# A change to a kernel

A Trainium2 kernel in raw Bass. Each change is traced through the code before it is run; then its result is given, and at the end why.

## The inputs

From the reference program:

~~~python
D_MODEL = 1024
BATCH = 1
SEQ = 256
DEPTH = 2
N_MIXERS = 2
N_RG_LAYERS = (DEPTH + 1) // 2
N_NSA_LAYERS = DEPTH // 2
RMS_EPS = 1e-6
D_FF = 4 * D_MODEL
D_RNN = D_MODEL
RG_BLOCKS = 4
RG_BLOCK_W = D_RNN // RG_BLOCKS
CONV_W = 4
RG_C = 8.0
N_HEADS = 16
HEAD_DIM = D_MODEL // N_HEADS
N_KV_GROUPS = 4
HEADS_PER_GROUP = N_HEADS // N_KV_GROUPS
CMP_LEN = 32
CMP_STRIDE = 16
CMP_RATIO = CMP_LEN // CMP_STRIDE
SLC_LEN = 64
N_SELECT = 16
WINDOW = 512
Q_BLOCK = 128
Q_COLS = N_HEADS * HEAD_DIM
KV_COLS = N_KV_GROUPS * HEAD_DIM
GATE_COLS = 3 * N_HEADS
NSA_IN_COLS = Q_COLS + 6 * KV_COLS + GATE_COLS
ALIBI_MAX = 8.0
NEG_INF = -1e30
FORCE_BONUS = 1e4
CHUNK = 64
N_A = DEPTH // 2
N_B = DEPTH - N_A
ALPHA = (2.0 * DEPTH) ** 0.25
BETA = (8.0 * DEPTH) ** -0.25
A_HEAD_DIM = 64
A_HEADS = D_MODEL // A_HEAD_DIM
LORA_W = 64
LORA_A = 64
LORA_G = 128
GN_EPS = 64e-5
B_HEAD_DIM = 64
B_HEADS = D_MODEL // (2 * B_HEAD_DIM)
SUBLN_EPS = 1e-5
REL_BUCKETS = 32
REL_MAX_DIST = 128
def setup_inputs(seed=0):
    out = dict(first_inputs(seed))
    for name, value in second_inputs(seed + 1).items():
        if name != "x":
            out[name + "_2"] = value
    return out
def setup_inputs(seed=0):
    import zlib
    import numpy as np
    out = dict(_drawn_inputs(seed))
    spreads = {}
    factors = {'norm_mix': 4.052,
     'norm_final': 2.861,
     'rg_b_a': 8.0,
     'rg_b_x': 8.0,
     'nsa_b_gate': 51.377,
     'nsa_pe_k': 60.474,
     'nsa_pe_v': 39.862,
     'a_w1_2': 5.345,
     'a_w2_2': 5.247,
     'a_a0_2': 6.697,
     'a_lnx_g_2': 16.612,
     'a_lnx_b_2': 44.118,
     'b_lam_2': 3.976,
     'b_subln_g_2': 5.523,
     'norm_ffn': 3.864}
    for name, (base, spread) in spreads.items():
        noise = np.random.default_rng([zlib.crc32(name.encode()), seed]).standard_normal(out[name].shape)
        drawn = base * np.exp(spread * noise) if base else spread * noise
        out[name] = __import__('jax').numpy.asarray(drawn.astype(out[name].dtype))
    for name, factor in factors.items():
        out[name] = (out[name] * factor).astype(out[name].dtype)
    return out
~~~

## The kernel

This version passes the check below. Parts that the changes do not touch are left out, as marked.

~~~python
import math
from contextlib import ExitStack
import concourse.bass as bass
import numpy as np
from concourse import mybir
P = 128
D = 1024
T = 256
NC = D // P
FF = 4 * D
TILE = 4096
RING = 3
# ... lines 13 to 21 left out
CMP_LEN, CMP_STRIDE = 32, 16
NCMP = T // CMP_STRIDE - 1
# ... lines 24 to 32 left out
TILE_ORDER = (
    ["rg_x0", "rg_x1", "rg_gates", "rg_y0", "rg_y1", "rg_o0", "rg_o1"] + _mlp_tiles(0)
    + ["nsa_v", "nsa_c", "nsa_q0", "nsa_q1", "nsa_w1", "nsa_k", "nsa_o0", "nsa_o1"] + _mlp_tiles(1)
# ... lines 36 to 57 left out
CONST_COLS = [("dist", T), ("cmp_bias", 2 * 2 * 8 * NCMP), ("cmp_valid", 2), ("ident", P), ("mean_d", P),
# ... lines 59 to 67 left out
TURN, BANK, USE = {}, [], []
def _turns(name, n, first=None):
    TURN[name] = len(BANK)
    for i in range(n):
        b = (BANK[-1] + 1) % 8 if (first is None or i) and BANK else (first or 0)
        USE.append(BANK.count(b))
        BANK.append(b)
ACC, TR = {}, {}
def _norm_turns(i, order, transposes=True):
    ACC[i], TR[i] = {}, {}
    for j, half in enumerate(order):
        if j == 3 and transposes:
            for n in range(2):
                _turns(("tr", i, 0, n), 1, 4 + n)
                TR[i][(0, n)] = len(BANK) - 1
        _turns(("acc", i, half), 1, j)
        ACC[i][half] = len(BANK) - 1
    if transposes:
        for n in range(2):
            _turns(("tr", i, 1, n), 1, 6 + n)
            TR[i][(1, n)] = len(BANK) - 1
def _mlp_turns(layer):
    for b in range(FBLOCKS):
        _turns(("up", layer, b), 4, 4)
    _norm_turns(2 * layer + 2, [(0, 0), (0, 1), (1, 0), (1, 1)], layer < 3)
def _mixer_turns(layer):
    _norm_turns(2 * layer + 1, [(0, 0), (1, 0), (0, 1), (1, 1)])
_turns("first", 4, 4)
TR[0] = {(th, n): 2 * th + n for th in range(2) for n in range(2)}
for _n, _w in [("rg_x0", 2), ("tv", 1), ("rg_x1", 2), ("rg_gates", 8), ("rg_y", 4)]:
    _turns(_n, _w)
# ... lines 99 to 112 stand in the diff
_mixer_turns(1)
_mlp_turns(1)
for _n, _w in [("w_k", 4), ("w_h", 1), ("a_h", 1), ("g_h", 1), ("w_z", 4), ("a_z", 4), ("kk", 1), ("g_z", 4), ("kk_b", 4),
               ("w_r", 4), ("w_v", 4), ("bonus", 4), ("vt", 4), ("gram_b", 8), ("gram_l", 4), ("bt", 4),
               ("gram_k", 8), ("kt", 4)]:
    _turns(_n, _w)
for _l in range(1, LEVELS):
    _turns(("inv_t", _l), 4)
    _turns(("inv_xy", _l), 8 if _l < LEVELS - 1 else 4)
for _t in range(NT):
    _turns(("wkv", _t), 4 if _t < NT - 1 else 3)
for _n, _w in [("gn_m", 4), ("gn_v", 1), ("gn_b", 4)]:
    _turns(_n, _w)
_mixer_turns(2)
_mlp_turns(2)
for _n, _w in [("da_v", 4), ("da_q", 4), ("da_k", 4), ("bias", 6)]:
    _turns(_n, _w)
for _u in range(12):
    if _u < 8:
        _turns(("dscore", _u), 2)
    if 2 <= _u <= 9:
        _turns(("dpT", _u - 2), 1)
    if 3 <= _u <= 10:
        _turns(("dpv", _u - 3), 1)
    if _u >= 5 and _u % 2 == 1:
        _turns(("subln", (_u - 5) // 2), 1)
_mixer_turns(3)
_mlp_turns(3)
TURN_OF = {"rg_x0": ("rg_x0", 1), "rg_x1": ("rg_x1", 1), "rg_gates": ("rg_gates", 7), "rg_y0": ("rg_y", 1),
           "rg_y1": ("rg_y", 3), "rg_o0": (("acc", 1, (1, 0)), 0), "rg_o1": (("acc", 1, (1, 1)), 0),
           "nsa_c": ("c_in", 1), "nsa_q0": ("q", 1), "nsa_q1": ("q", 3), "nsa_w1": ("c_hid", 0), "nsa_k": ("k", 1),
# ... lines 144 to 148 left out
def build(nc, weights, params, consts, rows, heads, t5, x_in, out):
# ... lines 150 to 156 left out
    with ctx:
# ... lines 158 to 176 left out
        act_split = over("act_split", 4, [P, NC, 2, T])
        act_raw = work[:, 4:6, :].rearrange("p a f -> p (a f)").rearrange("p (c s t) -> p c s t", c=NC, s=2)
        JUNK, XN = 14, 15
        spread_at = (con_at + 4 * (T + 2 * 2 * 8 * NCMP + 2 - D)) // 32 * 32
# ... lines 181 to 189 left out
        NSA_Q = 6
        nsa_k = work[:, 7, 0:1024].rearrange("p (b c t) -> p b c t", b=2, c=2)
# ... lines 192 to 194 left out
        c_s = work[:, 13, 1024:1024 + 480].rearrange("p (a n) -> p a n", n=NCMP)
        c_blocks = work[:, 12, 0:2 * CMP_LEN * 2 * NCMP].rearrange("p (v l n) -> p v l n", v=2, l=CMP_LEN)
        c_p = work[:, 10, 0:1024].rearrange("p (h q j n) -> p h q j n", h=2, q=2, j=8)
        c_pT = work[:, 10, 1024:2048].rearrange("p (h c t) -> p h c t", h=2, c=2)
        nsa_s = work[:, 11:14, :].rearrange("p a f -> p (a f)").rearrange("p (u q b k) -> p u q b k", u=6, q=2, b=2)
        nsa_pT = work[:, 14:16, :].rearrange("p a f -> p (a f)")[:, 0:3072].rearrange("p (u b t) -> p u b t", u=4, b=2)
        gate_split = over("gate_split", 14, [P, 2, NC * 48])
        gate_rows = work[0:48, 15, 0:T]
        c_v = small[:, 0:256].rearrange("p (h c d) -> p h c d", h=2, c=2)
        c_hid = small[:, 256:256 + 4 * NCMP].rearrange("p (v n) -> p v n", v=2)
        c_k = small[:, 320:320 + 2 * NCMP]
# ... lines 206 to 237 left out
        def sig(name):
            if name not in sems:
                sems[name] = ctx.enter_context(nc.semaphore(name))
            return sems[name]
        slot_full = [sig(f"slot_full{i}") for i in range(RING)]
        bank_filled = sig("bank_filled")
# ... lines 244 to 255 left out
        def chunks(i):
            return work[:, i, :].rearrange("p (c t) -> p c t", c=NC)
        def view(ap, pattern):
            return bass.AP(ap.tensor, ap.offset, [list(ap.ap[0])] + [list(d) for d in pattern])
        def bank(q, n=512):
            return psum[:, BANK[q], 0:n]
        def bank2(q, a=2):
            return psum[:, BANK[q], :].rearrange("p (a t) -> p a t", a=a)
        def half(i):
            return slice(64 * i, 64 * i + 64)
# ... lines 266 to 287 left out
            def done(self, ins, name):
                self.n[name] = self.n.get(name, 0) + 1
                self.last = name
                ins.then_inc(sig(name), 1)
            def taken(self, ins, q):
                self.last = f"bank_taken{BANK[q]}"
                self.n[self.last] = USE[q] + 1
                ins.then_inc(bank_taken[BANK[q]], 1)
# ... lines 296 to 320 left out
        def _(pe):
            mm = nc.tensor.matmul
# ... lines 323 to 325 left out
            def idle(q, n):
                for _ in range(n):
                    mm(bank(q), zeros[:, :], view(zeros[:, 0:1], [[0, 512]]), start=True, stop=True)
# ... lines 329 to 340 left out
            def product(out, w_hi, w_lo, x_hi, x_lo, start, stop):
                mm(out, w_hi, x_hi, start=start, stop=False)
                mm(out, w_hi, x_lo, start=False, stop=False)
                return mm(out, w_lo, x_hi, start=False, stop=stop)
# ... lines 345 to 356 left out
            def project(name, q, src, ready=None, warm=0, beside=None):
                w_hi, w_lo = split_tile(name)
                for m in range(4):
                    if m % 2 == 0:
                        open_bank(q + m // 2)
                        if m == 0:
                            idle(q, warm)
                    for k in range(NC):
                        if m == 0 and k % 2 == 0:
                            quarter_in(name, k // 2)
                        if m == 0 and ready:
                            ready(k)
                        at = k * 512 + m * P
                        last = product(bank2(q + m // 2)[:, m % 2, :], w_hi[:, at:at + P], w_lo[:, at:at + P],
                                       src[:, k, 0, :], src[:, k, 1, :], k == 0, k == NC - 1)
                        if beside:
                            beside(8 * m + k)
                    if m % 2:
                        last.then_inc(bank_filled, 1)
            def project_whole(name, q, src, ready=None, warm=0):
                w = whole_tile(name)
                for m in range(4):
# ... lines 379 to 382 left out
                    for k in range(NC):
                        if m == 0 and ready:
                            ready(k)
                        last = mm(bank2(q + m // 2)[:, m % 2, :], w[:, k * 512 + m * P:k * 512 + m * P + P],
# ... lines 387 to 389 left out
            def project_tokens(name, turns, src, ready=None, beside=None):
                w_hi, w_lo = split_tile(name)
                for th, q in enumerate(turns):
                    t = slice(P * th, P * th + P)
                    open_bank(q)
                    for k in range(NC):
# ... lines 396 to 400 left out
                        mm(bank(q), src[:, k, 0, t], w_hi[:, f], start=(k == 0), stop=False)
                        mm(bank(q), src[:, k, 0, t], w_lo[:, f], start=False, stop=False)
                        last = mm(bank(q), src[:, k, 1, t], w_hi[:, f], start=False, stop=(k == NC - 1))
                        if beside:
                            beside(th, k)
# ... lines 406 to 418 left out
            def mlp(layer, warm):
                acc = ACC[2 * layer + 2]
                for half in acc:
                    open_bank(acc[half])
                for b in range(FBLOCKS):
                    name = f"up{layer}_{b}"
                    w_hi, w_lo = split_tile(name)
                    for m in range(4):
# ... lines 427 to 430 left out
                        for k in range(NC):
# ... lines 432 to 436 left out
                            last = product(bank(q, T), w_hi[:, at:at + P], w_lo[:, at:at + P],
                                           act_split[:, k, 0, :], act_split[:, k, 1, :], k == 0, k == NC - 1)
# ... lines 439 to 441 left out
                    def down(m, th, n, pairs, start, stop):
                        for i, (a, w) in enumerate(pairs):
                            f = slice(m * D + n * 512, m * D + n * 512 + 512)
                            last = mm(bank(acc[(th, n)]), up_split[:, m, a, P * th:P * th + P], w[:, f],
# ... lines 446 to 473 left out
            project("rg_x0", TURN["rg_x0"], act_split, lambda k: acts_in(0, k), warm=8)
# ... lines 475 to 478 left out
            mm(psum[0:8, BANK[q], 0:384], col("rel_bias", 0, 8)[0:32, :], t5_onehot,
               start=True, stop=True).then_inc(bank_filled, 1)
            project("rg_x1", TURN["rg_x1"], act_split)
# ... lines 482 to 484 left out
            for blk in range(4):
                pe.wait_ge(sig("xc_split"), blk + 1)
                for g in range(2):
                    q = TURN["rg_gates"] + 2 * blk + g
                    open_bank(q)
                    for m in range(2):
                        for k in range(2):
                            at = ((g * 4 + blk) * 2 + k) * 256 + m * P
                            last = product(bank2(q)[:, m, :], w_hi[:, at:at + P], w_lo[:, at:at + P],
# ... lines 494 to 496 left out
            project("rg_y0", TURN["rg_y"], act_split)
            project("rg_y1", TURN["rg_y"] + 2, act_split)
# ... lines 499 to 509 left out
            def second_norm(i):
                def beside(th, k):
                    if (th, k) in ((0, 5), (0, 6)):
                        norm(i, 1, halves=(k - 5,))
                return beside
            project_tokens("nsa_v", [TURN["v"], TURN["v"] + 1], act_split, first_values(2), second_norm(2))
            project("nsa_c", TURN["c_in"], act_split)
# ... lines 517 to 519 left out
            mm(bank(q, 2), cst("mean_d", slice(0, 64)), small[0:64, SM_LAM:SM_LAM + 2],
               start=True, stop=True).then_inc(bank_filled, 1)
            project("nsa_q0", TURN["q"], act_split)
# ... lines 523 to 525 left out
            def compress(step):
                for l in (2 * step % CMP_LEN, 2 * step % CMP_LEN + 1):
# ... lines 528 to 530 left out
                    for hf in range(2):
                        last = mm(psum[half(hf), BANK[hid], kv * 32:kv * 32 + 2 * NCMP],
                                  w_cmp[half(hf), (kv * CMP_LEN + l) * DH:(kv * CMP_LEN + l + 1) * DH],
                                  c_blocks[half(hf), kv, l, :], start=(l == 0), stop=(l == CMP_LEN - 1))
                return last
            project("nsa_q1", TURN["q"] + 2, act_split, beside=lambda step: step < 31 and compress(step))
# ... lines 537 to 540 left out
            for k in range(NC):
                f = slice(k * 48, k * 48 + 48)
                last = product(psum[0:48, BANK[q], 0:T], gate_split[:, 0, f], gate_split[:, 1, f],
                               act_split[:, k, 0, :], act_split[:, k, 1, :], k == 0, k == NC - 1)
            last.then_inc(bank_filled, 1)
            read_out(pe, TURN["c_hid"])
            q = TURN["c_k"]
            open_bank(q)
            for hf in range(2):
                last = mm(psum[half(hf), BANK[q], 0:2 * NCMP], col("w2", 0, DH)[half(hf), :],
                          c_hid[half(hf), 0, :], start=True, stop=True)
            last.then_inc(bank_filled, 1)
            for hf in range(2):
                q = TURN["c_v"] + hf
                open_bank(q)
                for c in range(2):
                    for i in range(4):
                        last = mm(psum[32 * i:32 * i + NCMP, BANK[q], c * DH:c * DH + DH],
                                  c_hid[half(hf), 1, c * NCMP:(c + 1) * NCMP], col("w2", DH, DH)[half(hf), :],
                                  start=True, stop=True)
                last.then_inc(bank_filled, 1)
            c_scores = TURN["c_score"]
# ... lines 563 to 569 stand in the diff
                    for th in range(2):
# ... lines 571 to 589 stand in the diff
                    for q in turns:
                        open_bank(q)
                    for br in range(2):
                        for hf, q in enumerate(turns):
                            last = mm(bank(q)[:, br * T:br * T + P * (th + 1)],
                                      chunks(NSA_Q)[half(hf), j, th * P:th * P + P],
                                      nsa_k[half(hf), br, j // 4, 0:P * (th + 1)], start=True, stop=True)
                            if br:
                                last.then_inc(bank_filled, 1)
            def compressed_transposes():
                pe.wait_ge(sig("c_probs"), 1)
                for hf in range(2):
                    q = TURN["c_pT"] + hf
                    open_bank(q)
                    for c in range(2):
                        for th in range(2):
                            last = nc.tensor.transpose(
                                bank(q)[:, (c * 2 + th) * P:(c * 2 + th) * P + P],
                                c_p[:, hf, th, 4 * c:4 * c + 4, :].rearrange("p a b -> p (a b)"), cst("ident"))
                    last.then_inc(bank_filled, 1)
            def nsa_transposes(j):
                for hf in range(2):
                    u = 2 * j + hf
                    pe.wait_ge(sig("probs_scaled"), 2 * u + 2)
                    for br in range(2):
                        q = TURN[("pT", j)] + 2 * hf + br
                        open_bank(q)
                        for at, th, kb in ((0, 0, 0), (1, 1, 0), (2, 1, 1)):
                            last = nc.tensor.transpose(bank(q)[:, at * P:at * P + P],
                                                       nsa_s[:, u % 6, th, br, kb * P:kb * P + P], cst("ident"))
                        last.then_inc(bank_filled, 1)
            def nsa_values(j):
                c, i = j // 4, j % 4
                q = TURN[("pv", j)]
                open_bank(q)
                for turn in range(4):
                    read_out(pe, TURN[("pT", j)] + turn)
                o = [psum[half(hf), BANK[q], :] for hf in range(2)]
                for hf in range(2):
                    mm(o[hf][:, 0:T], c_v[32 * i:32 * i + NCMP, hf, c, :], c_pT[32 * i:32 * i + NCMP, hf, c, :],
                       start=True, stop=False)
                for br in range(2):
                    for hf in range(2):
                        mm(o[hf][:, P:T], nsa_v[:, 1, br, 2 * c + hf, :], nsa_pT[:, (2 * j + hf) % 4, br, T:T + P],
                           start=False, stop=False)
                    for hf in range(2):
                        last = mm(o[hf][:, 0:T], nsa_v[:, 0, br, 2 * c + hf, :], nsa_pT[:, (2 * j + hf) % 4, br, 0:T],
                                  start=False, stop=(br == 1))
                last.then_inc(bank_filled, 1)
            for i in range(2):
                read_out(pe, TURN["k"] + i)
# ... lines 641 to 654 stand in the diff
                read_out(pe, TURN[("pv", k)])
            project_out("nsa_o", 3, act_split, first_half(heads_in))
            norm(3, 1, 14)
            mlp(1, 6)
            norm(4, 1, 12)
            def lora_up(q, w, at, n, out_rows, src, ready):
                pe.wait_ge(sig("mixed"), 4 * ready)
                open_bank(q)
                for k in range(NC):
                    last = mm(psum[out_rows, BANK[q], 0:T], w[:, at + k * n:at + k * n + n], src[:, k, :],
                              start=(k == 0), stop=(k == NC - 1))
                last.then_inc(bank_filled, 1)
            def lora_down(q0, w, at, rows, hid, hid_turn):
                read_out(pe, hid_turn)
                for m in range(NC):
                    q = q0 + m // 2
                    if m % 2 == 0:
                        open_bank(q)
                    last = mm(bank2(q)[:, m % 2, :], w[rows, at + m * P:at + m * P + P], hid,
# ... lines 674 to 676 left out
            def head_sums(q0, src, ready=None, counts=None):
                for i in range(4):
# ... lines 679 to 682 left out
                    mm(bank(q), cst("mean_head"), src[:, i * 512:i * 512 + 512],
                       start=True, stop=True).then_inc(bank_filled, 1)
            def head_rows(q, src, ready, counts):
                open_bank(q)
                for c in range(NC):
                    if c % 2 == 0:
                        pe.wait_ge(sig(ready), counts[c // 2])
                    last = mm(psum[0:16, BANK[q], 0:T], cst("head")[:, 14 - 2 * c:30 - 2 * c], src[:, c, :],
                              start=(c == 0), stop=(c == NC - 1))
                last.then_inc(bank_filled, 1)
            def head_spread(q0):
                for c in range(NC):
# ... lines 695 to 697 left out
                    last = mm(bank2(q)[:, c % 2, :], spread[:, c * P:c * P + P], head_rstd, start=True, stop=True)
                    if c % 2:
                        last.then_inc(bank_filled, 1)
            def per_unit(q, c0, fn, width):
                open_bank(q)
                for c in range(c0, c0 + 512 // (NT * width)):
                    for tc in range(NT):
                        for hf in range(2):
                            at = ((c - c0) * NT + tc) * width
                            lhsT, rhs = fn(half(hf), c, tc)
                            last = mm(psum[half(hf), BANK[q], at:at + width], lhsT, rhs, start=True, stop=True)
# ... lines 709 to 735 left out
            project("rw_r0", TURN["w_r"], act_split, r_in)
            project("rw_r1", TURN["w_r"] + 2, act_split)
            project("rw_v0", TURN["w_v"], v_split, v_in)
            project("rw_v1", TURN["w_v"] + 2, v_split)
# ... lines 740 to 788 left out
            for tc in range(NT):
# ... lines 790 to 792 left out
                def heads(q, terms):
                    open_bank(q)
                    for c in range(NC):
                        for i, term in enumerate(terms):
                            for hf in range(2):
                                lhsT, rhs = term(half(hf), c)
                                last = mm(psum[half(hf), BANK[q], c * CH:c * CH + CH], lhsT, rhs,
# ... lines 800 to 822 left out
            project_out("rw_o", 5, act_split, first_half(y_in))
# ... lines 824 to 826 left out
            project_tokens("da_v0", [v, v + 1], act_split, first_values(6), second_norm(6))
            project_tokens("da_v1", [v + 2, v + 3], act_split)
            project("da_q0", TURN["da_q"], act_split)
            project("da_q1", TURN["da_q"] + 2, act_split)
            project("da_k0", TURN["da_k"], act_split)
            project("da_k1", TURN["da_k"] + 2, act_split)
            pe.wait_ge(sig("bias_in"), 32)
            for i in range(6):
                q = TURN["bias"] + i
                open_bank(q)
                mm(bank(q), cst("flip"), buf(11, 2)[:, 512 * i:512 * i + 512],
# ... lines 838 to 842 left out
            for u in range(12):
                if u < 8:
                    for sub in range(2):
                        q = TURN[("dscore", u)] + sub
                        open_bank(q)
                        mm(bank(q)[:, 0:P], chunks(DA_Q)[half(sub), u, 0:P], chunks(DA_K)[half(sub), u, 0:P],
                           start=True, stop=True)
                        mm(bank(q)[:, P:P + T], chunks(DA_Q)[half(sub), u, P:T], chunks(DA_K)[half(sub), u, :],
# ... lines 851 to 861 left out
                if 3 <= u <= 10:
# ... lines 863 to 867 left out
                    mm(bank(q)[:, 0:P], v0, da_pT[:, v % 2, 0:P], start=True, stop=True)
                    mm(bank(q)[:, P:T], v0, da_pT[:, v % 2, P:T], start=True, stop=False)
                    mm(bank(q)[:, P:T], v1, da_pT[:, v % 2, T:T + P],
                       start=False, stop=True).then_inc(bank_filled, 1)
                if u >= 5 and u % 2 == 1:
# ... lines 873 to 876 left out
                    mm(bank(q), cst("mean_d"), buf(DA_SQ)[:, i * 512:i * 512 + 512],
# ... lines 878 to 881 left out
            project_out("da_o", 7, act_split, first_half(o_in))
# ... lines 883 to 885 left out
        def _(act):
# ... lines 887 to 889 left out
            def filled(q):
                act.wait_ge(bank_filled, q + 1)
            def split(name, quarters=range(4)):
                n = TILE_AT[name]
                for quarter in quarters:
# ... lines 895 to 899 left out
                    A(high[:, HIGH_SLOT[name], f], ring[:, n % RING, f], ACT.Copy).then_inc(weights_high, 1)
# ... lines 901 to 913 left out
            def acts_high(i, th, n):
                q = TR[i][(th, n)]
                filled(q)
                done(A(act_split[:, 4 * n:4 * n + 4, 0, P * th:P * th + P], bank2(q, 4), ACT.Copy), "acts_high")
            def norm(i, next_tile=None):
                def out(th):
                    for n in range(2):
                        if i == 4:
                            q = TR[4][(th, n)]
                            filled(q)
                            taken(A(chunks(RW_X8)[:, 4 * n:4 * n + 4, P * th:P * th + P], bank2(q, 4), ACT.Copy), q)
# ... lines 925 to 936 left out
                for half in order[0:2]:
                    if i < 5:
                        square(i, *half)
# ... lines 940 to 951 left out
            def mlp(layer, next_tile):
                for b in range(FBLOCKS):
                    for m in range(4):
# ... lines 955 to 959 left out
                        A(up_split[:, m, 0, :], up_sq[:, m, :], ACT.Copy).then_inc(sig("up_high"), 1)
# ... lines 961 to 964 left out
            def values_high(dst, src, i, ready, name):
                act.wait_ge(sig(ready), i + 1)
                done(A(dst[:, 2 * i:2 * i + 2, 0, :], src[:, 2 * i:2 * i + 2, 1, :], ACT.Copy), name)
# ... lines 968 to 970 left out
            done(A(small[:, SM_SP:SM_SP + 8], small[:, SM_SP:SM_SP + 8], ACT.Exp, scale=-1.0), "sp_exp")
            split("rg_x1")
            act.wait_ge(sig("conv_padded"), 1)
            def conv_in(i):
                q = TURN[f"rg_x{i // 2}"] + i % 2
                filled(q)
                taken(A(rg_xp[:, 2 * i:2 * i + 2, 3:3 + T], bank2(q), ACT.Copy), q)
            def xc_high(i):
                act.wait_ge(sig("conv_done"), i + 1)
                done(A(xc_split[:, 2 * i:2 * i + 2, 0, :], chunks(RG_XC)[:, 2 * i:2 * i + 2, :], ACT.Copy), "xc_high")
# ... lines 981 to 984 left out
            taken(A(tv_rows[0:8, :], psum[0:8, BANK[q], 0:384], ACT.Copy), q)
# ... lines 986 to 994 left out
            for blk in range(4):
                for g, (dst, bias) in enumerate(((RG_R, "b_a"), (RG_I, "b_x"))):
                    q = TURN["rg_gates"] + 2 * blk + g
                    filled(q)
                    for m in range(2):
                        c = 2 * blk + m
                        ins = A(chunks(dst)[:, c, :], bank2(q)[:, m, :], ACT.Sigmoid, bias=col(bias, c))
# ... lines 1002 to 1005 left out
            for i in range(2):
                for c in range(4 * i, 4 * i + 4):
                    A(chunks(RG_A)[:, c, :], chunks(RG_R)[:, c, :], ACT.Exp, scale=small[:, SM_SP + 16 + c:SM_SP + 17 + c])
# ... lines 1009 to 1016 left out
            for i in range(3):
                q = TURN["rg_y"] + i
                filled(q)
                taken(A(chunks(RG_Y)[:, 2 * i:2 * i + 2, :], bank2(q), ACT.Gelu_apprx_tanh), q)
# ... lines 1021 to 1024 left out
            taken(A(chunks(RG_Y)[:, 6:8, :], bank2(q), ACT.Gelu_apprx_tanh), q)
# ... lines 1026 to 1033 left out
            done(A(gate_split[:, 0, :], w_gate, ACT.Copy), "gate_high")
            for i in range(2):
                q = TURN["v"] + i
                filled(q)
                taken(A(nsa_v[:, i, :, :, :].rearrange("p b g d -> p (b g d)"), bank(q), ACT.Copy), q)
            split("nsa_q0")
            for kv in range(2):
                q = TURN["c_in"] + kv
                filled(q)
                taken(A(c_in[:, kv, :, :], bank2(q), ACT.Copy), q)
            q = TURN["lam"]
            filled(q)
            taken(A(small[:, SM_LAM:SM_LAM + 2], bank(q, 2), ACT.Exp, scale=float(D)), q)
            split("nsa_q1")
            def queries(i):
                q = TURN["q"] + i
                filled(q)
                taken(A(chunks(NSA_Q)[:, 2 * i:2 * i + 2, :], bank2(q), ACT.Copy, scale=DH ** -0.5), q)
            queries(0)
            queries(1)
            split("nsa_k")
            queries(2)
            queries(3)
            q = TURN["c_hid"]
            filled(q)
            A(c_hid[:, 0, :], bank(q)[:, 0:2 * NCMP], ACT.Gelu_apprx_tanh)
            taken(A(c_hid[:, 1, :], bank(q)[:, 32:32 + 2 * NCMP], ACT.Gelu_apprx_tanh), q)
            q = TURN["gate"]
            filled(q)
# ... lines 1063 to 1072 stand in the diff
                    filled(q)
                    done(A(act_split[:, j - 4, 0, :], bank(q, T), ACT.Copy), "heads_high")
                if j < 8:
                    for th in range(2):
                        for u in (2 * j, 2 * j + 1):
                            read_out(act, TURN[("score", j)] + 2 * th + u % 2)
                            for br in range(2):
                                s = nsa_s[:, u % 6, th, br, 0:P * (th + 1)]
                                at = (u % 6) * 4 + th * 2 + br
# ... lines 1082 to 1095 stand in the diff
            norm(3, "up1_0")
            mlp(1, None)
            norm(4)
            for i in range(4):
                q = TURN["w_k"] + i
                filled(q)
                taken(A(chunks(RW_K)[:, 2 * i:2 * i + 2, :], bank2(q), ACT.Copy), q)
            q = TURN["w_h"]
            filled(q)
            taken(A(lora_h[0:64, 0, :], psum[0:64, BANK[q], 0:T], ACT.Tanh), q)
            q = TURN["a_h"]
            filled(q)
            taken(A(lora_h[64:128, 0, :], psum[64:128, BANK[q], 0:T], ACT.Copy), q)
            q = TURN["g_h"]
            filled(q)
            taken(A(lora_h[:, 1, :], bank(q, T), ACT.Sigmoid), q)
            for i in range(2):
                act.wait_ge(sig("kk_scaled"), i + 1)
                done(A(buf(RW_TMP)[:, i * 1024:i * 1024 + 1024], buf(RW_KK)[:, i * 1024:i * 1024 + 1024],
                       ACT.Square), "kk_sq")
            def sigmoids(name, dst, bias):
                for c in range(NC):
                    q = TURN[name] + c // 2
                    filled(q)
                    ins = A(chunks(dst)[:, c, :], bank2(q)[:, c % 2, :], ACT.Sigmoid, bias=col(bias, c))
# ... lines 1121 to 1123 left out
            for i in range(4):
                values_high(act_split, act_raw, i, "r_raw", "r_high")
# ... lines 1126 to 1130 left out
            for i in range(4):
                q = TURN["g_z"] + i
                filled(q)
                taken(A(chunks(RW_G)[:, 2 * i:2 * i + 2, :], bank2(q), ACT.Copy), q)
# ... lines 1135 to 1138 left out
            done(A(buf(RW_P), buf(RW_LC), ACT.Exp, scale=-KAPPA), "decay_p")
            act.wait_ge(sig("log_decay"), 2)
            done(A(buf(RW_SIG), buf(RW_SIG), ACT.Exp, scale=-KAPPA), "decay_prev")
            done(A(buf(RW_LC), buf(RW_LC), ACT.Exp, scale=KAPPA), "decay_inv")
            def receptance(i):
                q = TURN["w_r"] + i
                filled(q)
                taken(A(chunks(RW_R)[:, 2 * i:2 * i + 2, :], bank2(q), ACT.Copy), q)
# ... lines 1147 to 1153 left out
            for i in range(4):
                q = TURN["w_v"] + i
                taken(A(chunks(RW_V)[:, 2 * i:2 * i + 2, :], bank2(q), ACT.Copy), q)
            act.wait_ge(sig("decayed"), 4)
            for name, dst in (("vt", RW_VT), ("bt", RW_BT), ("kt", RW_KT)):
                for i in range(4):
                    q = TURN[name] + i
                    filled(q)
                    taken(A(buf(dst)[:, i * 512:i * 512 + 512], bank(q), ACT.Copy), q)
            for l in range(1, LEVELS):
                for i in range(4):
                    q = TURN[("inv_t", l)] + i
                    filled(q)
                    taken(A(buf(RW_T1)[:, i * 512:i * 512 + 512], bank(q), ACT.Copy), q)
                if l < 5:
                    split("rw_o0", [l - 1])
            for tc in range(NT):
                q = TURN[("wkv", tc)]
                filled(q)
                taken(A(rw_g.rearrange("p c i -> p (c i)"), bank(q), ACT.Copy), q)
                filled(q + 1)
                taken(A(rw_u.rearrange("p c i -> p (c i)"), bank(q + 1), ACT.Copy), q + 1)
                filled(q + 2)
                taken(A(chunks(RW_YO)[:, :, tc * CH:tc * CH + CH],
                       bank(q + 2).rearrange("p (c i) -> p c i", c=NC), ACT.Copy), q + 2)
# ... lines 1179 to 1184 left out
            for i in range(4):
                values_high(act_split, act_raw, i, "y_raw", "y_high")
# ... lines 1187 to 1191 left out
            def feature_major(name, dst, i, scale=1.0):
                q = TURN[name] + i
                filled(q)
                taken(A(chunks(dst)[:, 2 * i:2 * i + 2, :], bank2(q), ACT.Copy, scale=scale), q)
            for i in range(4):
                q = TURN["da_v"] + i
                filled(q)
                taken(A(da_v[:, i % 2, (i // 2) * 512:(i // 2) * 512 + 512], bank(q), ACT.Copy), q)
# ... lines 1200 to 1212 left out
            for u in range(14):
                if u < 8:
                    for sub in range(2):
                        act.wait_ge(sig("da_logits"), 2 * u + sub + 1)
                        for th in range(2):
                            s = da_s[:, u % 4, sub, P * th:P + T * th]
                            at = (u % 4) * 4 + sub * 2 + th
                            ins = A(s, s, ACT.Exp, bias=small[:, SM_MAX + at:SM_MAX + at + 1],
                                    accum_out=small[:, SM_SUM + at:SM_SUM + at + 1])
                        done(ins, "da_probs")
                if 2 <= u <= 9:
# ... lines 1224 to 1228 left out
                    taken(A(da_pT[:, v % 2, :], bank(q, 384), ACT.Copy), q)
                if 3 <= u <= 10:
# ... lines 1231 to 1233 left out
                    taken(A(chunks(DA_O)[:, v, :], bank(q, T), ACT.Copy), q)
# ... lines 1235 to 1242 left out
                if u >= 8 and u % 2 == 0:
                    values_high(act_split, act_raw, (u - 8) // 2, "o_raw", "o_high")
            values_high(act_split, act_raw, 3, "o_raw", "o_high")
# ... lines 1246 to 1250 left out
        def _(dve):
# ... lines 1252 to 1254 left out
            def filled(q):
                dve.wait_ge(bank_filled, q + 1)
# ... lines 1257 to 1306 left out
            def acts_low(i, th, n):
# ... lines 1308 to 1310 left out
                taken(V.tensor_tensor(act_split[:, c, 1, t], bank2(q, 4), act_split[:, c, 0, t].bitcast(f32),
# ... lines 1312 to 1477 left out
            for kv in range(2):
                read_out(dve, TURN["c_in"] + kv)
                for c in range(2):
                    src = view(c_in[:, kv, c, :], [[1, CMP_LEN], [CMP_STRIDE, NCMP]])
                    pe_l = view(col("pe", kv * CMP_LEN), [[1, CMP_LEN], [0, NCMP]])
                    ins = V.tensor_tensor(c_blocks[:, kv, :, c * NCMP:(c + 1) * NCMP], src, pe_l, ALU.add)
# ... lines 1484 to 1490 left out
            split("nsa_k")
            q = TURN["c_k"]
            filled(q)
            taken(V.tensor_copy(c_k, bank(q, 2 * NCMP)), q)
            for hf in range(2):
                q = TURN["c_v"] + hf
                filled(q)
                for i in range(4):
                    r = slice(32 * i, 32 * i + NCMP)
                    ins = V.tensor_copy(c_v[r, hf, :, :].rearrange("p c d -> p (c d)"), psum[r, BANK[q], 0:2 * DH])
                taken(ins, q)
            q = TURN["gate_t"]
            filled(q)
            taken(V.tensor_scalar(small[:, 352:448], bank(q, 96), 1.0, 0.5, ALU.add, ALU.mult), q)
            def logits(j):
                if j >= 3:
                    filled(TURN[("pT", j - 3)] + 3)
                elif j == 2:
                    dve.wait_ge(sig("c_probs"), 1)
                for th in range(2):
                    nk = P * (th + 1)
                    for hf in range(2):
                        u = 2 * j + hf
                        q = TURN[("score", j)] + 2 * th + hf
                        filled(q)
                        for br in range(2):
                            at = SM_MAX + (u % 6) * 4 + th * 2 + br
                            ins = V.tensor_tensor_reduce(nsa_s[:, u % 6, th, br, 0:nk], bank2(q)[:, br, 0:nk],
                                                         nsa_bias[:, u, T - nk:T], -1.0, MASKED, ALU.add, ALU.min,
                                                         small[:, at:at + 1])
                            if br == 0:
                                done(ins, "vector_step")
                        taken(ins, q)
            def factors(j):
                dve.wait_ge(sig("probs"), 4 * j + 4)
                at = (2 * j % 6) * 4
                sums, fac = small[:, SM_SUM + at:SM_SUM + at + 8], small[:, SM_FAC + at:SM_FAC + at + 8]
                step(V.reciprocal(sums, sums))
                settle()
                shape = [[4, 2], [2, 2], [1, 2]]
                done(V.tensor_tensor(view(fac, shape), view(sums, shape),
                                     view(gates[:, 0, 1, j:j + 1], [[8, 2], [48, 2], [16, 2]]), ALU.mult), "factors")
            def compressed_logits():
                for hf in range(2):
                    q = TURN["c_score"] + hf
                    filled(q)
                    s = c_s[:, hf * 16:hf * 16 + 16, :]
                    taken(V.tensor_tensor(s, bank(q, 256).rearrange("p (a n) -> p a n", n=16)[:, :, 0:NCMP],
                                          cst("cmp_bias").rearrange("p (h a n) -> p h a n", h=2, n=NCMP)[:, hf, :, :],
                                          ALU.add), q)
                    settle()
                step(V.tensor_reduce(cmax, c_s, AX.X, ALU.max))
                settle()
                done(V.tensor_tensor(c_s, c_s, view(cmax, [[1, 32], [0, NCMP]]), ALU.subtract), "c_logits")
            def compressed_probs():
                dve.wait_ge(sig("c_exp"), 1)
                step(V.tensor_reduce(csum, c_s, AX.X, ALU.add))
                settle()
                step(V.reciprocal(csum, csum))
                settle()
                for hf in range(2):
                    for th in range(2):
                        ins = V.scalar_tensor_tensor(csum[:, (hf * 2 + th) * 8:(hf * 2 + th) * 8 + 8],
                                                     csum[:, (hf * 2 + th) * 8:(hf * 2 + th) * 8 + 8],
                                                     cst("cmp_valid")[:, th:th + 1],
                                                     gates[:, th, 0, hf * 8:hf * 8 + 8], ALU.mult, ALU.mult)
                step(ins)
                settle()
# ... lines 1559 to 1586 stand in the diff
            norm(3, "up1_0")
            mlp(1, None)
            norm(4)
            for n in range(2):
                c = slice(4 * n, 4 * n + 4)
                for th in range(2):
                    read_out(dve, TR[4][(th, n)])
                step(V.tensor_tensor(chunks(RW_XX)[:, c, 1:T], chunks(RW_X8)[:, c, 0:T - 1], chunks(RW_X8)[:, c, 1:T],
                                     ALU.subtract))
                step(V.tensor_scalar(chunks(RW_XX)[:, c, 0:1], chunks(RW_X8)[:, c, 0:1], -1.0, None, ALU.mult))
            settle()
            def mix(i, dst, name):
                for c in range(NC):
                    ins = V.scalar_tensor_tensor(dst(c), chunks(RW_XX)[:, c, :], col("mu", 8 * i + c),
                                                 chunks(RW_X8)[:, c, :], ALU.mult, ALU.add)
                    if c % 2:
                        done(ins, name)
            mix(2, lambda c: chunks(RW_MIX_K)[:, c, :], "mixed")
# ... lines 1605 to 1626 left out
            for i in range(4):
                values_low(act_split, act_raw, i, "r_high", "r_split")
# ... lines 1629 to 1683 left out
            for c in range(NC):
                q = TURN["gram_b"] + c
                filled(q)
                taken(V.tensor_tensor(rw_gb[:, c, :, :], bank2(q, NT), gram_mask, ALU.mult), q)
            for i in range(4):
                q = TURN["gram_l"] + i
                filled(q)
                taken(V.tensor_tensor(units_of(RW_X)[:, 8 * i:8 * i + 8, :], bank2(q, 8),
                                      view(cst("inv_mask0"), [[0, 8], [1, CH]]), ALU.mult), q)
            for c in range(NC):
                q = TURN["gram_k"] + c
                filled(q)
                taken(V.tensor_tensor(rw_gk[:, c, :, :], bank2(q, NT), gram_mask, ALU.mult), q)
# ... lines 1697 to 1708 left out
            for l in range(1, LEVELS):
                both = l < LEVELS - 1
                for i in range(4):
                    x8 = units_of(RW_X)[:, 8 * i:8 * i + 8, :]
                    y8 = y_u[:, 8 * i:8 * i + 8, :]
                    if both:
                        q = TURN[("inv_xy", l)] + 2 * i
                        filled(q + 1)
                        taken(V.tensor_tensor(x8, x8, bank2(q, 8), ALU.add), q)
# ... lines 1718 to 1721 left out
                    taken(V.tensor_tensor(y8, y8, bank2(q, 8), ALU.add), q)
# ... lines 1723 to 1757 left out
            def gn_out(i):
# ... lines 1759 to 1762 left out
                taken(V.tensor_tensor(y, y, bank2(q), ALU.mult), q)
# ... lines 1764 to 1766 left out
            for i in range(4):
                if i < 3:
                    gn_out(i + 1)
                values_low(act_split, act_raw, i, "y_high", "y_split")
# ... lines 1771 to 1785 left out
            for u in range(15):
# ... lines 1787 to 1826 left out
                if u >= 8 and u % 2 == 0:
# ... lines 1828 to 1834 left out
                    values_low(act_split, act_raw, i, "o_high", "o_split")
# ... lines 1836 to 1840 left out
        def _(pool):
# ... lines 1842 to 1853 left out
            for u in range(16):
                head = (2 * (u // 8) + u % 2) * 4 + u // 2 % 4
                nc.gpsimd.tensor_scalar(nsa_bias[:, u, :], cst("dist"), -slope(head), None,
                                        ALU.mult).then_inc(sig("bias_done"), 1)
# ... lines 1858 to 1903 left out
def _consts():
# ... lines 1905 to 1909 left out
    n = np.arange(NCMP)
    bias = np.zeros((P, 2, 2, 8, NCMP))
    for hf in range(2):
        for th in range(2):
# ... lines 1914 to 2005 left out
~~~

## The check

Each version is built for the chip and then run in the instruction-level simulator with its race detector on. The run must end, and the outputs must be finite and agree with the reference within bounds. A version can fail by a data race, a semaphore race, a deadlock, NaN or inf, wrong values, a read of memory that it has not written, or a refusal by the build. The simulator fills memory that was never written with NaN and refuses most reads of bytes that still belong to an earlier tile.

## Change 1, to the kernel above

~~~diff
--- before.py
+++ after.py
@@ -99,14 +99,14 @@
 _mixer_turns(0)
 _mlp_turns(0)
 for _n, _w in [("v", 2), ("c_in", 2), ("lam", 1), ("q", 4), ("c_hid", 1), ("gate", 1),
-               ("c_k", 1), ("c_v", 2), ("gate_t", 1), ("k", 2), ("c_score", 2)]:
+               ("c_k", 1), ("c_v", 2), ("gate_t", 1), ("c_score", 2), ("k", 2)]:
     _turns(_n, _w)
 for _u in range(11):
+    if _u == 2:
+        _turns("c_pT", 2)
     if _u < 8:
         _turns(("score", _u), 4)
     if 2 <= _u <= 9:
-        if _u == 2:
-            _turns("c_pT", 2)
         _turns(("pT", _u - 2), 4)
     if _u >= 3:
         _turns(("pv", _u - 3), 1)
@@ -563,7 +563,7 @@
             for hf in range(2):
                 open_bank(c_scores + hf)
             def beside_keys(step):
-                if step == 10:
+                if step == 0:
                     q = TURN["gate_t"]
                     open_bank(q)
                     read_out(pe, TURN["gate"])
@@ -571,19 +571,21 @@
                         last = nc.tensor.transpose(bank(q)[:, th * 48:th * 48 + 48], gate_rows[:, th * P:th * P + P],
                                                    cst("ident", slice(0, 48))[:, 0:48])
                     last.then_inc(bank_filled, 1)
-                if step == 15:
+                if step == 3:
                     for i in range(4):
                         read_out(pe, TURN["q"] + i)
                     read_out(pe, TURN["c_k"])
-                if step >= 16:
-                    th, j = (step - 16) // 8, step % 8
-                    at = (th * 8 + j) * 16
-                    return [mm(bank(c_scores + hf)[:, at:at + NCMP], chunks(NSA_Q)[half(hf), j, th * P:th * P + P],
-                               c_k[half(hf), (j // 4) * NCMP:(j // 4 + 1) * NCMP], start=True, stop=True)
-                            for hf in range(2)]
-            project("nsa_k", TURN["k"], act_split, beside=lambda step: step < 31 and beside_keys(step))
-            for last in beside_keys(31):
-                last.then_inc(bank_filled, 1)
+                if 4 <= step < 12:
+                    for th in range(2):
+                        at = (th * 8 + step - 4) * 16
+                        for hf in range(2):
+                            last = mm(bank(c_scores + hf)[:, at:at + NCMP],
+                                      chunks(NSA_Q)[half(hf), step - 4, th * P:th * P + P],
+                                      c_k[half(hf), ((step - 4) // 4) * NCMP:((step - 4) // 4 + 1) * NCMP],
+                                      start=True, stop=True)
+                            if (step, th) == (11, 1):
+                                last.then_inc(bank_filled, 1)
+            project("nsa_k", TURN["k"], act_split, beside=beside_keys)
             def nsa_scores(j):
                 for th in range(2):
                     turns = [TURN[("score", j)] + 2 * th + hf for hf in range(2)]
@@ -641,14 +643,15 @@
                 read_out(pe, TURN["v"] + i)
                 read_out(pe, TURN["c_v"] + i)
             for j in range(11):
+                if j == 2:
+                    compressed_transposes()
                 if j < 8:
                     nsa_scores(j)
-                if j == 2:
-                    compressed_transposes()
+                if 2 <= j <= 9:
+                    nsa_transposes(j - 2)
+                if j == 3:
                     for i in range(2):
                         read_out(pe, TURN["c_pT"] + i)
-                if 2 <= j <= 9:
-                    nsa_transposes(j - 2)
                 if j >= 3:
                     nsa_values(j - 3)
             def heads_in(k):
@@ -1063,10 +1066,14 @@
             act.wait_ge(sig("gate_bias"), 1)
             taken(A(gate_rows, psum[0:48, BANK[q], 0:T], ACT.Tanh, scale=0.5,
                     bias=small[0:48, SM_BGATE:SM_BGATE + 1]), q)
-            for i in range(2):
-                q = TURN["k"] + i
-                filled(q)
-                taken(A(nsa_k[:, i, :, :], bank2(q), ACT.Copy), q)
+            q = TURN["k"]
+            filled(q)
+            taken(A(nsa_k[:, 0, :, :], bank2(q), ACT.Copy), q)
+            act.wait_ge(sig("c_logits"), 1)
+            done(A(c_s, c_s, ACT.Exp), "c_exp")
+            q = TURN["k"] + 1
+            filled(q)
+            taken(A(nsa_k[:, 1, :, :], bank2(q), ACT.Copy), q)
             for j in range(12):
                 if j >= 4:
                     q = TURN[("pv", j - 4)]
@@ -1082,14 +1089,15 @@
                                 ins = A(s, s, ACT.Exp, scale=-1.0, bias=small[:, SM_MAX + at:SM_MAX + at + 1],
                                         accum_out=small[:, SM_SUM + at:SM_SUM + at + 1])
                             done(ins, "probs")
-                if j == 0:
-                    act.wait_ge(sig("c_logits"), 1)
-                    done(A(c_s, c_s, ACT.Exp), "c_exp")
-                if j == 2:
+                if j == 1:
                     for i in range(2):
                         q = TURN["c_pT"] + i
                         filled(q)
                         taken(A(c_pT[:, i, :, :].rearrange("p c t -> p (c t)"), bank(q), ACT.Copy), q)
+                if 2 <= j <= 9:
+                    q = TURN[("pT", j - 2)] + 3
+                    filled(q)
+                    taken(A(nsa_pT[:, (2 * j - 3) % 4, 1, :], bank(q, 384), ACT.Copy), q)
                 if 3 <= j <= 6:
                     split("nsa_o0", [j - 3])
             split("nsa_o1")
@@ -1559,28 +1567,24 @@
                 done(V.tensor_tensor(buf(10)[:, 0:1024].rearrange("p (a n) -> p a n", n=32)[:, :, 0:NCMP], c_s,
                                      view(csum, [[1, 32], [0, NCMP]]), ALU.mult), "c_probs")
             cmax, csum = small[:, SM_CMAX:SM_CMAX + 32], small[:, SM_CSUM:SM_CSUM + 32]
-            pool_done = sig("bias_done")
-            dve.wait_ge(pool_done, 16)
+            compressed_logits()
+            compressed_probs()
+            dve.wait_ge(sig("bias_done"), 16)
             for j in range(12):
                 if j < 8:
                     logits(j)
-                if j == 0:
-                    compressed_logits()
                 if 1 <= j <= 8:
                     factors(j - 1)
-                if j == 1:
-                    compressed_probs()
                 if j >= 4:
                     q = TURN[("pv", j - 4)]
                     dve.wait_ge(sig("heads_high"), j - 3)
                     taken(V.tensor_tensor(act_split[:, j - 4, 1, :], bank(q, T), act_split[:, j - 4, 0, :].bitcast(f32),
                                           ALU.subtract), q)
                 if 2 <= j <= 9:
-                    for hf in range(2):
-                        for br in range(2):
-                            q = TURN[("pT", j - 2)] + 2 * hf + br
-                            filled(q)
-                            taken(V.tensor_copy(nsa_pT[:, (2 * j - 4 + hf) % 4, br, :], bank(q, 384)), q)
+                    for hf, br in ((0, 0), (0, 1), (1, 0)):
+                        q = TURN[("pT", j - 2)] + 2 * hf + br
+                        filled(q)
+                        taken(V.tensor_copy(nsa_pT[:, (2 * j - 4 + hf) % 4, br, :], bank(q, 384)), q)
                 if 3 <= j <= 6:
                     split("nsa_o0", [j - 3])
             split("nsa_o1")
~~~

### Trace

1. Hunks in order.
 - The turn table puts `c_score` before `k`, and `c_pT` before `score` 2.
 - `beside_keys` moves gate transposes to step 0, waits to step 3 and compressed scores to steps 4 to 11. The tail call at step 31 goes.
 - The PE loop moves `compressed_transposes()` ahead of `nsa_scores(2)`, and the `c_pT` waits to j == 3.
 - ACT puts the `c_exp` step between the two `k` evacuations, takes `c_pT` at j == 1, and takes `pT`+3 into `nsa_pT`.
 - DVE runs the compressed softmax before the loop, moves the `bias_done` wait after it, and copies three `pT` turns.

2. Does `bank_filled` still count in turn order? Number `v` as 0: `q` 5-8, `c_hid` 9, `gate` 10, `c_k` 11, `c_v` 12-13, `gate_t` 14, `c_score` 15-16, `k` 17-18, `score` 0 19-22, `score` 1 23-26, `c_pT` 27-28, `score` 2 29-32, `pT` 0 33-36, `score` 3 37-40, `pT` 1 41-44, `pv` 0 45, `score` 4 46-49, `pT` 2 50-53, `pv` 1 54. PE increments for 14 at step 0, for 15 and 16 at `(step, th) == (11, 1)` with hf 0 then 1, for 17 at step 15 and for 18 at step 31. Matmuls complete in program order, per the Trainium skill's TensorE page. The order matches.

3. Are all compressed scores computed once? Steps 4..11 give j = 0..7, each with th 0,1 and hf 0,1. Column `at=(th*8+j)*16` runs 0 to 240, the same layout as before and as the reader's `(a n)` view with n=16. Key group `(step-4)//4` is 0 at step 7 and 1 at step 8. All 32 products are present. They lie in banks other than 17's, so `start=True` clears no bits of the open key group.

4. Can PE stall inside `project`? Opening 15, 16 needs 7, 8, taken by ACT in `queries`. Opening 17 needs 9 and 14 needs 6; both are taken without anything from the key projection's result. Step 0 waits for `gate`, which ACT takes after `queries(3)`. Step 3 waits for `c_k`, which DVE takes right after `split("nsa_k")`, before it waits for `gate_t`. Bank 18 opens at step 16 and needs 10, already awaited. No cycle here.

5. Does ACT's wait on `c_logits` before `k`+1 close a loop? DVE issues `c_logits` after `gate_t`, needing only turns 15, 16 filled at step 11. ACT then issues `c_exp`, and DVE's `compressed_probs` continues. PE finishes 18 independently, and ACT takes it. `nsa_scores(0)` comes after `read_out(pe, TURN["k"] + i)` for both. It closes.

6. Is compressed memory free earlier? `c_s` is tile 13 at 1024..1503, `c_p` is tile 10 at 0..1023. DVE writes them after turn 15 is filled, so the PE reads for `c_hid`, `gate` and `gate_t` are complete. ACT work up to `gate_rows` is also behind it, because `gate_t` waited for `gate`. ACT's next writes touch `nsa_k` in tile 7. `nsa_bias` has an omitted address, but in the unchanged loop it must coexist with `c_p` and `nsa_s`. Scores u=5 occupy tile 13 from 1024, the bytes of `c_s`; `logits(2)` still waits for `c_probs`, and `c_probs` is issued on the same DVE queue. `compressed_probs` reads `gates`, written by the `gate_t` turn; later `settle()` calls and the `c_exp` wait lie between.

7. What of the moved `dve.wait_ge(sig("bias_done"), 16)`? Its data, `nsa_bias`, is first read in `logits(0)`, after the wait. `cmp_bias`, `cmp_valid` and `gates` are not written by the printed Pool loop. Nothing is exposed.

8. The new `c_pT` position: PE at j=2 opens 27, 28, needing 19, 20 from `logits(0)`, and waits for `c_probs`. ACT at j=1 first handles exponentials of `score` 1 and then waits for 28. PE reaches it without ACT's j=1 work. Then 29-32 need 21-24, and 33-36 need 25-28: 25, 26 from `logits(1)`, 27, 28 from ACT at j=1. `probs_scaled` for u=0,1 follows `factors(0)` at DVE j=1. No cycle.

9. Does the late `read_out` of `c_pT` matter? The first `c_pT` use is `nsa_values(0)` at j=3, after it. Banks 27, 28 were already awaited to open 35, 36.

10. ACT's new copy: at j=2 it takes turn 36, u=(2·2−3)%4=1, br=1, exactly the omitted DVE pair (1,1). At j=4 it takes 53 into slot 1; at j=9 it takes `pT` 7+3 into slot 15%4=3. DVE's pairs (0,0),(0,1),(1,0) are disjoint. Source is PSUM fp32 and destination SBUF, legal for ScalarE.

11. Is slot reuse ordered for ACT? Slot 1 is rewritten at j=4 after `filled(53)`; `nsa_values(0)` increments for turn 45, earlier. At j=9, slot 3's old reader `nsa_values(5)` was issued at PE step 8, before `nsa_transposes(7)`. Readers wait all four turns by `read_out(pe, TURN[("pT", j)] + turn)`, whichever engine takes them. In tile 15, slots 2 and 3 cover 0..1023 including `gate_rows`, whose reader finished at turn 14.

12. Deadlock through the new ACT wait, trip j=3: PE opens 41-44 needing 33-36; ACT takes 36 at j=2 after exponentials of j=2, which need only `logits(2)`. Trip j=4: 53 needs 45, taken by DVE at j=4 after `logits(4)`, `factors(3)` and `heads_high`. ACT gave `probs` 16 at j=3 and `heads_high` first at j=4, before waiting on 53. `logits(4)` needs 44 filled and 46-49; 49 needs 41, taken by DVE at j=3. Every edge points backward.

13. The tail: step 8 uses `pT` 6 and `pv` 5, step 9 `pT` 7 and `pv` 6, step 10 `pv` 7. `pT` 7+0..3 need `pT` 5+2, `pT` 5+3, `pv` 4, `pT` 6+0: DVE j=7, ACT j=7, DVE j=8, DVE j=8. ACT at j=9 waits after taking `pv` 5, and nothing earlier needs it. Later turns keep their count, so banks downstream are unchanged.

14. Do bank semaphores mix increments from ACT and DVE? Turn 53 (ACT) follows 45 (DVE) in one bank, and PE's `open_bank(53)` waits for 45 before filling. Increments remain ordered.

15. Ranking: no fault was found. The riskiest new access is ACT's write of `nsa_pT[(2*j-3)%4, 1]`, closed by `filled(q)` behind the earlier `pv` fill and by PE's `read_out` of all four `pT` turns. Remaining doubt lies in omitted Pool, loader and tile-placement lines. The forecast is a pass.

Verdict before the run: it passes the check (chance of passing: 90 in 100).

### Result

The version passed the check. It also gave the right result on a Trainium2 chip.

## Why change 1 passed

A near version deadlocked:

~~~text
DeadlockException: Deadlock detected!
simulate(): machine quiescent with 55 timeline(s) still parked — deadlock:
  core 0 I-11704: parked on SemWait { wait: SyncWait { sync_type: semaphore, id: 103, ant_name: Some("bank_filled"), wait_mode: sem_ge_imm, wait_value: Some(160), wait_reg: None }, receive_overhead_ns: 8 }
  core 0 I-128: parked on SemWait { wait: SyncWait { sync_type: semaphore, id: 103, ant_name: Some("bank_filled"), wait_mode: sem_ge_imm, wait_value: Some(164), wait_reg: None }, receive_overhead_ns: 0 }
[cut]
~~~

From that version to this one:

~~~diff
--- before.py
+++ after.py
@@ -100,5 +100,5 @@
 _mlp_turns(0)
 for _n, _w in [("v", 2), ("c_in", 2), ("lam", 1), ("q", 4), ("c_hid", 1), ("gate", 1),
-               ("c_k", 1), ("c_v", 2), ("gate_t", 1), ("k", 2), ("c_score", 2)]:
+               ("c_k", 1), ("c_v", 2), ("gate_t", 1), ("c_score", 2), ("k", 2)]:
     _turns(_n, _w)
 for _u in range(11):
@@ -580,8 +580,10 @@
                         at = (th * 8 + step - 4) * 16
                         for hf in range(2):
-                            mm(bank(c_scores + hf)[:, at:at + NCMP],
-                               chunks(NSA_Q)[half(hf), step - 4, th * P:th * P + P],
-                               c_k[half(hf), ((step - 4) // 4) * NCMP:((step - 4) // 4 + 1) * NCMP],
-                               start=True, stop=True).then_inc(sig("c_scored"), 1)
+                            last = mm(bank(c_scores + hf)[:, at:at + NCMP],
+                                      chunks(NSA_Q)[half(hf), step - 4, th * P:th * P + P],
+                                      c_k[half(hf), ((step - 4) // 4) * NCMP:((step - 4) // 4 + 1) * NCMP],
+                                      start=True, stop=True)
+                            if (step, th) == (11, 1):
+                                last.then_inc(bank_filled, 1)
             project("nsa_k", TURN["k"], act_split, beside=beside_keys)
             def nsa_scores(j):
@@ -1538,7 +1540,7 @@
                                      view(gates[:, 0, 1, j:j + 1], [[8, 2], [48, 2], [16, 2]]), ALU.mult), "factors")
             def compressed_logits():
-                dve.wait_ge(sig("c_scored"), 32)
                 for hf in range(2):
                     q = TURN["c_score"] + hf
+                    filled(q)
                     s = c_s[:, hf * 16:hf * 16 + 16, :]
                     taken(V.tensor_tensor(s, bank(q, 256).rearrange("p (a n) -> p a n", n=16)[:, :, 0:NCMP],
~~~

The easiest place to break is the pairing of turns with increments. `filled(q)` waits for `bank_filled` at `q + 1`, so by the code every turn in the table needs one increment, given in table order. Here `c_score` stands before `k`. Both its increments come under `if (step, th) == (11, 1)`, before the key projection's own at steps 15 and 31.

The near version reserved the two `c_score` turns but signalled their matmuls on `c_scored`, leaving `bank_filled` two short from there on. With 8 feed-forward blocks (inferred from `FF` and four 128-column pieces per block; `FBLOCKS` is not printed), `pT` 7+3 is turn 159, whose wait is for 160. The near version's PE reaches 158 after that transpose and 159 after `pv` 6. `nsa_values(7)` then needs `pT` 7+3 read out, while its copy on ACT waits for 160. The pair is likely, since the message names no engines. Earlier heads survive because PE issues further scores or transposes before their values.

The wait for 164 likely belongs to the output-projection accumulator turn 163 and is downstream. Restoring the increments, with the swap keeping them in turn order, closes this.

The trace in hindsight. Step 2 decided it: it matched the increments for 14, 15, 16, 17 and 18 with the turn table. Steps 4, 5, 8, 12 and 13 close the slot and queue cycles, and their turn numbers recount correctly.

One false detail is in step 13: "ACT at j=9 waits after taking `pv` 5". ACT only waits for it and copies it under `heads_high`; DVE does the `taken`. The conclusion stands.

Steps 8 and 14 rest on left-out bodies of the `probs_scaled` producer and `open_bank`, and step 6 leaves the address of `nsa_bias` open. The simulator pass settles these for this schedule as to races and values there; the chip run adds a right result.

To carry over. When bank turns are reordered or their signals moved, check that each turn in the table still gives exactly one increment of the shared counter, in table order; a missing one may stall only at the last trips, where no later fill makes up the count.
